# A change to a kernel

A Trainium2 kernel in Tile. Each change is traced through the code before it is run; then its result is given, and at the end why.

## The inputs

From the reference program:

~~~python
D_MODEL = 2048
BATCH = 1
SEQ = 256
DEPTH = 2
D_MIX = D_MODEL
HEAD_DIM = 128
D_ATTN = D_MIX // 2
D_GMLP = D_MIX - D_ATTN
N_HEADS = D_ATTN // HEAD_DIM
GMLP_GROUP = 128
N_GMLP_GROUPS = D_GMLP // GMLP_GROUP
CHUNK = 128
DILATED_PATTERNS = ((128, 1), (512, 4), (2048, 16))
BLK = 64
ROPE_THETA = 10000.0
D_FF = -(-(8 * D_MODEL) // (3 * 256)) * 256
D_IN = 3 * D_ATTN + 2 * D_GMLP
EPS = 1e-6
NEG = -1e30
kernel_name = "hybrid_dilated_attn_gmlp_encoder"
_drawn_inputs = setup_inputs
def setup_inputs(seed: int = 0) -> dict:
    key = jax.random.key(seed)
    ks = jax.random.split(key, 14)
    f32 = jnp.float32
    nrm = lambda k, shape, scale: jax.random.normal(k, shape, f32) * scale
    gain = lambda k, shape: 1.0 + 0.02 * jax.random.normal(k, shape, f32)
    return {
        "x": jax.random.normal(ks[0], (BATCH, SEQ, D_MODEL), f32),
        "norm1_g": gain(ks[1], (DEPTH, D_MODEL)),
        "w_in": nrm(ks[2], (DEPTH, D_MODEL, D_IN), D_MODEL ** -0.5),
        "gmlp_ln_g": gain(ks[3], (DEPTH, D_GMLP)),
        "w_spatial": nrm(ks[4], (DEPTH, N_GMLP_GROUPS, CHUNK, CHUNK), CHUNK ** -0.5),
        "b_spatial": gain(ks[5], (DEPTH, N_GMLP_GROUPS, CHUNK)),
        "mix_norm_attn_g": gain(ks[6], (DEPTH, D_ATTN)),
        "mix_norm_gmlp_g": gain(ks[7], (DEPTH, D_GMLP)),
        "w_out": nrm(ks[8], (DEPTH, D_MIX, D_MODEL), D_MIX ** -0.5),
        "norm2_g": gain(ks[9], (DEPTH, D_MODEL)),
        "w_gate": nrm(ks[10], (DEPTH, D_MODEL, D_FF), D_MODEL ** -0.5),
        "w_up": nrm(ks[11], (DEPTH, D_MODEL, D_FF), D_MODEL ** -0.5),
        "w_down": nrm(ks[12], (DEPTH, D_FF, D_MODEL), D_FF ** -0.5),
        "final_g": gain(ks[13], (D_MODEL,)),
    }
def setup_inputs(seed=0):
    import zlib
    import numpy as np
    out = dict(_drawn_inputs(seed))
    spreads = {}
    factors = {'gmlp_ln_g': 5.87,
     'b_spatial': 5.575,
     'mix_norm_attn_g': 3.695,
     'mix_norm_gmlp_g': 3.834,
     'norm2_g': 3.74,
     'final_g': 2.786}
    for name, (base, spread) in spreads.items():
        noise = np.random.default_rng([zlib.crc32(name.encode()), seed]).standard_normal(out[name].shape)
        drawn = base * np.exp(spread * noise) if base else spread * noise
        out[name] = __import__('jax').numpy.asarray(drawn.astype(out[name].dtype))
    for name, factor in factors.items():
        out[name] = (out[name] * factor).astype(out[name].dtype)
    return out
~~~

## The kernel

This version passes the check below.

~~~python
from contextlib import ExitStack
import concourse.bass as bass
import concourse.tile as tile
from concourse import mybir
from concourse._compat import with_exitstack
from concourse.masks import make_identity
F32 = mybir.dt.float32
F32R = mybir.dt.float32r
AF = mybir.ActivationFunctionType
ALU = mybir.AluOpType
AX = mybir.AxisListType
P = 128
D = 2048
SEQ = 256
DEPTH = 2
NT = SEQ // P
HD = 128
NH = 8
DA = NH * HD
DG = D - DA
NG = DG // P
DFF = 5632
DIN = 3 * DA + 2 * DG
NB = 512
KD = D // P
EPS = 1e-6
NEG = -1e30
SCALE = HD ** -0.5
KR = 4
GC = 2 * KD + 2 * 8
FF_PARTS = (6, 5)
CH = 1024
KCH = {"tok": 2, "feat": 4}
LA_DMA = 2
LA_SPLIT = 3
START = 2
WARM = 4
TAIL = 3
TERMS = ((0, 0), (0, 1), (1, 0))
W_IN = (("q", 0, 0), ("k", 2, 0), ("v", 4, 0), ("q", 1, 1), ("k", 3, 1), ("v", 5, 1),
        ("gv", 8, 0), ("gv", 9, 1), ("u", 6, 0), ("u", 7, 1))
def _units():
    for l in range(DEPTH):
        for what, blk, half in W_IN:
            yield l, "w_in", "tok", 0, KD, blk * NB, what, half
        for what, row, kt in (("oa", 0, NH), ("og", DA, NG)):
            for m in range(KD // 2):
                yield l, "w_out", "feat", row, kt, m * 2 * P, what, m
        j0 = 0
        for i, nj in enumerate(FF_PARTS):
            for m in range(2 * j0, 2 * (j0 + nj)):
                yield l, "w_gate", "feat", 0, KD, m * 2 * P, "gate", m
                yield l, "w_up", "feat", 0, KD, m * 2 * P, "up", m
            form, width = ("feat", 2 * P) if l + 1 < DEPTH else ("tok", NB)
            for m in range(D // width):
                yield l, "w_down", form, j0 * NB, nj * KR, m * width, f"down{i}", m
            j0 += nj
@with_exitstack
def encoder_kernel(ctx: ExitStack, tc: tile.TileContext, x, w, ws, lng, cols, fg, cs, msk, out):
    nc = tc.nc
    PSUM = bass.MemoryType.PSUM
    cpool = ctx.enter_context(tc.tile_pool(name="const", bufs=1))
    xpool = ctx.enter_context(tc.tile_pool(name="x", bufs=5))
    hpool = ctx.enter_context(tc.tile_pool(name="h", bufs=4))
    mpool = ctx.enter_context(tc.tile_pool(name="mf", bufs=6))
    rawp = ctx.enter_context(tc.tile_pool(name="raw", bufs=3))
    hip = ctx.enter_context(tc.tile_pool(name="hi", bufs=4))
    lop = ctx.enter_context(tc.tile_pool(name="lo", bufs=4))
    s4p = ctx.enter_context(tc.tile_pool(name="s4", bufs=4))
    s2p = ctx.enter_context(tc.tile_pool(name="s2", bufs=2))
    smp = ctx.enter_context(tc.tile_pool(name="small", bufs=4))
    mmp = ctx.enter_context(tc.tile_pool(name="mm", bufs=2, space=PSUM))
    sdp = ctx.enter_context(tc.tile_pool(name="sd", bufs=4, space=PSUM))
    ctx.enter_context(tc.manual_schedule())
    ident = cpool.tile([P, P], F32, name="ident")
    make_identity(nc, ident)
    ones = cpool.tile([P, P], F32, name="ones")
    nc.vector.memset(ones, 1.0)
    mhalf = cpool.tile([P, 1], F32, name="mhalf")
    nc.vector.memset(mhalf, -0.5)
    early = cpool.tile([P, 1], F32, name="early")
    nc.scalar.activation(out=early, in_=ones[:, :1], func=AF.Copy)
    warm = sdp.tile([P, P], F32, tag="sd", name="warm")
    for _ in range(WARM):
        nc.tensor.matmul(warm, lhsT=ident, rhs=ident, start=True, stop=True)
    xt = [xpool.tile([P, KR, SEQ], F32, tag="x", name=f"xt_{b}") for b in range(KD // KR)]
    colt = cpool.tile([P, DEPTH * (GC + NG)], F32, name="colt")
    cst = cpool.tile([P, NT, 2, HD], F32, name="cst")
    mskt = cpool.tile([P, NT, SEQ], F32, name="mskt")
    csr = cpool.tile([P, NT, 2, HD], F32, name="csr")
    def load_x(k0, k1):
        b = k0 // KR
        nc.sync.dma_start(out=xt[b][:, k0 - b * KR:k1 - b * KR, :], in_=x[:, k0:k1, :])
    def xpair(m):
        return xt[m // 2][:, 2 * (m % 2):2 * (m % 2) + 2, :]
    def gcol(l, which, k):
        return colt[:, l * GC + {"n1": 0, "a": KD, "g": KD + 8, "n2": KD + 16}[which] + k:][:, 0:1]
    def bcol(l, g):
        c = DEPTH * GC + l * NG + g
        return colt[:, c:c + 1]
    tasks = []
    state = {"slot": 0, "seq": 0}
    def spawn(gen, delay=0, cost=1):
        state["seq"] += 1
        tasks.append([state["slot"] + delay, state["seq"], gen, cost])
    def step(task):
        try:
            n = next(task[2])
            task[0] = state["slot"] + (n or 0)
        except StopIteration:
            tasks.remove(task)
    def run_side(limit=2):
        done = 0
        for task in sorted(tasks, key=lambda z: z[1]):
            if done >= limit:
                break
            if task[0] <= state["slot"]:
                step(task)
                done += task[3]
    def force(cond):
        while not cond():
            assert tasks, "nothing left to run"
            step(min(tasks, key=lambda z: (z[0], z[1])))
    class KTiles:
        def __init__(self, pool, tag, name):
            self.t = pool.tile([P, KR, 2, SEQ], F32R, tag=tag, name=name)
            self.ready = [False] * KR
        def part(self, hl, k, t):
            return self.t[:, k, hl, t * P:(t + 1) * P]
    def put_split(kt, k, src, g):
        hi = kt.t[:, k, 0, :]
        nc.scalar.activation(out=hi, in_=src, func=AF.Copy, scale=g)
        nc.vector.scalar_tensor_tensor(
            out=kt.t[:, k, 1, :], in0=src, scalar=g, in1=hi.bitcast(F32), op0=ALU.mult, op1=ALU.subtract
        )
        kt.ready[k] = True
    def put_split2(kt, k, src):
        hi = kt.t[:, k:k + 2, 0, :]
        nc.scalar.activation(out=hi, in_=src, func=AF.Copy)
        nc.vector.tensor_tensor(out=kt.t[:, k:k + 2, 1, :], in0=src, in1=hi.bitcast(F32), op=ALU.subtract)
        kt.ready[k] = kt.ready[k + 1] = True
    def split_evac(dst, src):
        hi, lo = (dst[:, i].rearrange("p a b -> p (a b)") for i in range(2))
        nc.scalar.activation(out=hi, in_=src, func=AF.Copy)
        nc.vector.tensor_tensor(out=lo, in0=src, in1=hi.bitcast(F32), op=ALU.subtract)
    def transposes(src, k, name):
        ps = sdp.tile([P, 2, NT, P], F32, tag="sd", name=name)
        for j in range(2):
            for t in range(NT):
                nc.tensor.transpose(ps[:, j, t, :], src[:, t, (k + j) * P:(k + j + 1) * P], ident)
        return ps
    def rstd_of(ss, n, name):
        r = smp.tile([P, NT], F32, tag="rstd", name=f"rstd_{name}", bufs=4)
        nc.vector.tensor_scalar(out=r, in0=ss, scalar1=1.0 / n, scalar2=EPS, op0=ALU.mult, op1=ALU.add)
        nc.gpsimd.tensor_tensor(out=r, in0=r, in1=mhalf.to_broadcast([P, NT]), op=ALU.pow)
        return r
    def rstd_over_features(sq, n, name):
        ps = sdp.tile([P, NT], F32, tag="sd", name=f"ss_{name}")
        for t in range(NT):
            nc.tensor.matmul(
                ps[:, t:t + 1], lhsT=sq[:, t * P:(t + 1) * P], rhs=ones[:, :1], start=True, stop=True
            )
        return rstd_of(ps, n, name)
    def to_row(r, name):
        diag = s2p.tile([P, NT, P], F32, tag="sm", name=f"diag_{name}")
        for t in range(NT):
            nc.vector.tensor_scalar(out=diag[:, t, :], in0=ident, scalar1=r[:, t:t + 1], scalar2=None, op0=ALU.mult)
        yield 1
        ps = sdp.tile([P, SEQ], F32, tag="sd", name=f"row_{name}")
        nc.tensor.matmul(ps, lhsT=ones, rhs=diag.rearrange("p t q -> p (t q)"), start=True, stop=True)
        row = smp.tile([P, SEQ], F32, tag="rb", name=f"rb_{name}", bufs=1)
        nc.scalar.activation(out=row, in_=ps, func=AF.Copy)
        return row
    class Norm:
        def __init__(self, l, which):
            self.l, self.which = l, which
            self.acc = s2p.tile([P, 2, SEQ], F32, tag="acc", name=f"acc_{which}_{l}", bufs=1)
            self.blocks = [None] * (KD // KR)
            self.n = 0
            self.rstd = None
        def put(self, m):
            l, w = self.l, self.which
            b, k = divmod(2 * m, KR)
            if self.blocks[b] is None:
                self.blocks[b] = KTiles(hpool, "h", f"h_{w}_{l}_{b}")
            for j in range(2):
                put_split(self.blocks[b], k + j, xt[b][:, k + j, :], gcol(l, w, 2 * m + j))
        def square(self, m):
            assert m == self.n
            if m == 0:
                nc.scalar.activation(out=self.acc, in_=xpair(m), func=AF.Square)
            else:
                sq = s2p.tile([P, 2, SEQ], F32, tag="junk", name=f"sq_{self.which}_{self.l}_{m}", bufs=1)
                nc.scalar.activation(out=sq, in_=xpair(m), func=AF.Square)
                nc.gpsimd.tensor_tensor(out=self.acc, in0=self.acc, in1=sq, op=ALU.add)
            self.n += 1
        def finish(self):
            name = f"{self.which}_{self.l}"
            a0 = self.acc[:, 0, :]
            nc.vector.tensor_tensor(out=a0, in0=a0, in1=self.acc[:, 1, :], op=ALU.add)
            yield 1
            r = rstd_over_features(a0, D, name)
            if self.which == "n2":
                yield 1
                r = yield from to_row(r, name)
            self.rstd = r
        def pair(self, m):
            self.square(m)
            yield 1
            self.put(m)
            if self.n == KD // 2:
                yield from self.finish()
        def early(self, m, wait):
            self.put(m)
            yield wait
            self.square(m)
            if self.n == KD // 2:
                yield 1
                yield from self.finish()
        def scale(self, t):
            force(lambda: self.rstd is not None)
            return self.rstd[:, t:t + 1]
        def row(self):
            force(lambda: self.rstd is not None)
            return self.rstd
        def lhs(self, k):
            force(lambda: self.blocks[k // KR] is not None and self.blocks[k // KR].ready[k % KR])
            return self.blocks[k // KR], k % KR
    class Mixer:
        def __init__(self, l, norm):
            self.l, self.norm = l, norm
            self.qk = {}
            self.done_heads = 0
            self.a = [None, None]
            self.g = [None, None]
            self.s2 = s2p.tile([P, SEQ], F32, tag="s2a", name=f"s2a_{l}", bufs=1)
            self.o = None
            self.ssg = smp.tile([P, NT, 2], F32, tag="ssg", name=f"ssg_{l}")
            self.v = [None, None]
            self.u = [None, None]
            self.gv = None
            self.csr = False
            self.gv_ready = False
        def load(self):
            l = self.l
            self.lng = s4p.tile([P, DG], F32, tag="s4", name=f"lng_{l}")
            self.ws = s4p.tile([P, NG, P], F32, tag="s4", name=f"ws_{l}")
            nc.sync.dma_start(out=self.ws, in_=ws[l])
            nc.sync.dma_start(out=self.lng, in_=lng[l:l + 1, :].to_broadcast([P, DG]))
            yield 0
        def rope(self, name, half, ps):
            if not self.csr:
                while self.norm.rstd is None:
                    yield 1
                for t in range(NT):
                    nc.vector.tensor_scalar(
                        out=csr[:, t], in0=cst[:, t], scalar1=self.norm.scale(t), scalar2=None, op0=ALU.mult
                    )
                self.csr = True
            dst = s4p.tile([P, NT, NB], F32, tag="s4", name=f"{name}n_{self.l}_{half}")
            for t in range(NT):
                src = ps[:, t].rearrange("p (h d) -> p h d", d=HD)
                a = dst[:, t, :].rearrange("p (h d) -> p h d", d=HD)
                b = s2p.tile([P, 4, HD], F32, tag="junk", name=f"rb_{name}_{self.l}_{half}_{t}", bufs=1)
                cos = csr[:, t:t + 1, 0, :].to_broadcast([P, 4, HD])
                h2 = HD // 2
                sn = csr[:, t:t + 1, 1, :]
                nc.vector.tensor_tensor(out=a, in0=src, in1=cos, op=ALU.mult)
                nc.vector.tensor_tensor(
                    out=b[:, :, :h2], in0=src[:, :, h2:], in1=sn[:, :, :h2].to_broadcast([P, 4, h2]), op=ALU.mult
                )
                nc.vector.tensor_tensor(
                    out=b[:, :, h2:], in0=src[:, :, :h2], in1=sn[:, :, h2:].to_broadcast([P, 4, h2]), op=ALU.mult
                )
                nc.vector.tensor_tensor(
                    out=dst[:, t, :], in0=dst[:, t, :], in1=b.rearrange("p h d -> p (h d)"), op=ALU.add
                )
                yield 1
            self.qk[name, half] = dst
            if name == "k":
                for h in range(4):
                    spawn(self.head(half * 4 + h), delay=2, cost=2)
        def value(self, half, ps):
            v = mpool.tile([P, 2, NT, NB], F32R, tag="mf", name=f"v_{self.l}_{half}")
            if half == 0:
                self.o = mpool.tile([P, NH, SEQ], F32, tag="mf", name=f"o_{self.l}")
            for t in range(NT):
                nc.scalar.activation(out=v[:, 0, t, :], in_=ps[:, t], func=AF.Copy, scale=self.norm.scale(t))
                nc.vector.scalar_tensor_tensor(
                    out=v[:, 1, t, :], in0=ps[:, t], scalar=self.norm.scale(t), in1=v[:, 0, t, :].bitcast(F32),
                    op0=ALU.mult, op1=ALU.subtract,
                )
            self.v[half] = v
        def head(self, h):
            l = self.l
            half, hh = divmod(h, 4)
            q, k = self.qk["q", half], self.qk["k", half]
            ps = sdp.tile([P, 2, NT, P], F32, tag="sd", name=f"qkp_{l}_{h}")
            for i, src in enumerate((q, k)):
                for t in range(NT):
                    nc.tensor.transpose(ps[:, i, t, :], src[:, t, hh * HD:(hh + 1) * HD], ident)
            qkT = s2p.tile([P, 2, 2, SEQ], F32R, tag="qkT", name=f"qkT_{l}_{h}")
            split_evac(qkT, ps.rearrange("p a t q -> p (a t q)"))
            yield 2
            sp = sdp.tile([P, NT, SEQ], F32, tag="sd", name=f"sp_{l}_{h}")
            for t in range(NT):
                for n, (a, b) in enumerate(TERMS):
                    nc.tensor.matmul(
                        sp[:, t, :], lhsT=qkT[:, a, 0, t * P:(t + 1) * P], rhs=qkT[:, b, 1, :],
                        start=(n == 0), stop=(n == len(TERMS) - 1),
                    )
            sm = s2p.tile([P, NT, SEQ], F32, tag="sm", name=f"sm_{l}_{h}")
            nc.vector.scalar_tensor_tensor(
                out=sm.rearrange("p t k -> p (t k)"), in0=sp.rearrange("p t k -> p (t k)"), scalar=SCALE,
                in1=mskt.rearrange("p t k -> p (t k)"), op0=ALU.mult, op1=ALU.add,
            )
            mx = smp.tile([P, NT], F32, tag="mx", name=f"mx_{l}_{h}")
            nc.vector.tensor_reduce(out=mx, in_=sm, axis=AX.X, op=ALU.max, negate=True)
            den = smp.tile([P, NT], F32, tag="den", name=f"den_{l}_{h}")
            for t in range(NT):
                nc.scalar.activation(
                    out=sm[:, t, :], in_=sm[:, t, :], func=AF.Exp, bias=mx[:, t:t + 1], accum_out=den[:, t:t + 1]
                )
            rden = smp.tile([P, NT], F32, tag="rden", name=f"rden_{l}_{h}")
            nc.vector.reciprocal(out=rden, in_=den)
            for t in range(NT):
                nc.vector.tensor_scalar(
                    out=sm[:, t, :], in0=sm[:, t, :], scalar1=rden[:, t:t + 1], scalar2=None, op0=ALU.mult
                )
            yield 3
            pt = sdp.tile([P, NT, NT, P], F32, tag="sd", name=f"ptp_{l}_{h}")
            for c in range(NT):
                for t in range(NT):
                    nc.tensor.transpose(pt[:, c, t, :], sm[:, t, c * P:(c + 1) * P], ident)
            pT = s2p.tile([P, 2, NT, SEQ], F32R, tag="pT", name=f"pT_{l}_{h}")
            split_evac(pT, pt.rearrange("p c t q -> p (c t q)"))
            yield 2
            while self.v[half] is None:
                yield 1
            v = self.v[half]
            op = sdp.tile([P, SEQ], F32, tag="sd", name=f"op_{l}_{h}")
            for c in range(NT):
                for n, (a, b) in enumerate(TERMS):
                    nc.tensor.matmul(
                        op, lhsT=v[:, a, c, hh * HD:(hh + 1) * HD], rhs=pT[:, b, c, :],
                        start=(c == 0 and n == 0), stop=(c == NT - 1 and n == len(TERMS) - 1),
                    )
            nc.scalar.activation(out=self.o[:, h, :], in_=op, func=AF.Copy, scale=gcol(l, "a", h))
            if self.done_heads == 0:
                nc.scalar.activation(out=self.s2, in_=op, func=AF.Square)
            else:
                sq = s2p.tile([P, SEQ], F32, tag="junk", name=f"sqa_{l}_{h}", bufs=1)
                nc.scalar.activation(out=sq, in_=op, func=AF.Square)
                nc.vector.tensor_tensor(out=self.s2, in0=self.s2, in1=sq, op=ALU.add)
            self.done_heads += 1
            if self.done_heads == NH:
                yield 2
                r = rstd_over_features(self.s2, DA, f"a_{l}")
                yield 1
                r = yield from to_row(r, f"a_{l}")
                for b in range(2):
                    self.a[b] = KTiles(mpool, "mf", f"a_{l}_{b}")
                    for k in range(0, KR, 2):
                        yield 1
                        src = self.o[:, b * KR + k:b * KR + k + 2, :]
                        nc.vector.tensor_tensor(
                            out=src, in0=src, in1=r.rearrange("p (a t) -> p a t", a=1).to_broadcast([P, 2, SEQ]), op=ALU.mult
                        )
                        put_split2(self.a[b], k, src)
        def gate_v(self, half, ps):
            if self.gv is None:
                self.gv = mpool.tile([P, NT, DG], F32, tag="mf", name=f"gv_{self.l}")
                self.bn = smp.tile([P, NT, 2, 6], F32, tag="bn", name=f"bn_{self.l}", bufs=1)
            for t in range(NT):
                dst = self.gv[:, t, half * NB:(half + 1) * NB]
                nc.scalar.activation(out=dst, in_=ps[:, t], func=AF.Gelu, scale=self.norm.scale(t))
                nc.vector.bn_stats(out=self.bn[:, t, half, :], in_=dst)
            if half == 1:
                spawn(self.layernorm())
        def layernorm(self):
            l = self.l
            mv = smp.tile([P, NT, 2], F32, tag="mv", name=f"mv_{l}", bufs=1)
            for t in range(NT):
                nc.vector.bn_aggr(out=mv[:, t, :], in_=self.bn[:, t])
            ve = smp.tile([P, NT], F32, tag="ve", name=f"ve_{l}", bufs=1)
            nc.vector.tensor_scalar(out=ve, in0=mv[:, :, 1], scalar1=EPS, scalar2=None, op0=ALU.add)
            r = smp.tile([P, NT], F32, tag="lnr", name=f"lnr_{l}", bufs=1)
            nc.gpsimd.tensor_tensor(out=r, in0=ve, in1=mhalf.to_broadcast([P, NT]), op=ALU.pow)
            yield 1
            for t in range(NT):
                nc.vector.tensor_scalar(
                    out=self.gv[:, t, :], in0=self.gv[:, t, :], scalar1=mv[:, t, 0:1], scalar2=r[:, t:t + 1],
                    op0=ALU.subtract, op1=ALU.mult,
                )
                nc.vector.tensor_tensor(out=self.gv[:, t, :], in0=self.gv[:, t, :], in1=self.lng, op=ALU.mult)
                yield 1
            yield 1
            self.gv_ready = True
        def gate_u(self, half, ps):
            u = s4p.tile([P, NT, NB], F32, tag="s4", name=f"u_{self.l}_{half}")
            for t in range(NT):
                nc.scalar.activation(out=u[:, t, :], in_=ps[:, t], func=AF.Gelu, scale=self.norm.scale(t))
            spawn(self.gating(half, u))
        def gating(self, half, u):
            l = self.l
            while not self.gv_ready:
                yield 1
            for g0 in (0, 2):
                mp = sdp.tile([P, 2, NT, P], F32, tag="sd", name=f"mix_{l}_{half}_{g0}")
                for j in range(2):
                    g = half * 4 + g0 + j
                    nc.tensor.matmul(
                        mp[:, j], lhsT=self.ws[:, g, :], rhs=self.gv[:, :, g * P:(g + 1) * P], start=True, stop=True
                    )
                for j in range(2):
                    g = half * 4 + g0 + j
                    uu = u[:, :, (g0 + j) * P:(g0 + j + 1) * P]
                    nc.vector.scalar_tensor_tensor(
                        out=uu, in0=mp[:, j], scalar=bcol(l, g), in1=uu, op0=ALU.add, op1=ALU.mult
                    )
                yield 1
            for t in range(NT):
                junk = s2p.tile([P, NB], F32, tag="junk", name=f"junkg_{l}_{half}_{t}", bufs=1)
                nc.scalar.activation(out=junk, in_=u[:, t, :], func=AF.Square, accum_out=self.ssg[:, t, half:half + 1])
            self.u[half] = u
            if half == 0:
                return
            tot = smp.tile([P, NT], F32, tag="totg", name=f"totg_{l}")
            nc.vector.tensor_tensor(out=tot, in0=self.ssg[:, :, 0], in1=self.ssg[:, :, 1], op=ALU.add)
            r = rstd_of(tot, DG, f"g_{l}")
            yield 1
            for b, u in enumerate(self.u):
                for t in range(NT):
                    nc.scalar.activation(out=u[:, t, :], in_=u[:, t, :], func=AF.Copy, scale=r[:, t:t + 1])
                yield 2
                kt = KTiles(mpool, "mf", f"g_{l}_{b}")
                self.g[b] = kt
                for k in (0, 2):
                    ps = transposes(u, k, f"tpg_{l}_{b}_{k}")
                    yield 1
                    for j in range(2):
                        put_split(kt, k + j, ps[:, j].rearrange("p t q -> p (t q)"), gcol(l, "g", b * KR + k + j))
        def lhs_a(self, k):
            force(lambda: self.a[k // KR] is not None and self.a[k // KR].ready[k % KR])
            return self.a[k // KR], k % KR
        def lhs_g(self, k):
            force(lambda: self.g[k // KR] is not None and self.g[k // KR].ready[k % KR])
            return self.g[k // KR], k % KR
    def add_halves(m, ps):
        xb = xpair(m)
        for i in range(2):
            nc.vector.tensor_tensor(out=xb, in0=ps[:, :, i * SEQ:(i + 1) * SEQ], in1=xb, op=ALU.add)
    class Ffn:
        def __init__(self, l, norm):
            self.l, self.norm = l, norm
            self.blocks = {}
            self.nat = None
        def scaled(self, what, m, ps):
            t = s4p.tile([P, 2, 2, SEQ], F32, tag="s4", name=f"{what}_{self.l}_{m}")
            rb = self.norm.row().rearrange("p (a t) -> p a t", a=1).to_broadcast([P, 4, SEQ])
            nc.vector.tensor_tensor(
                out=t.rearrange("p f a t -> p (f a) t"), in0=ps.rearrange("p f (a t) -> p (f a) t", a=2), in1=rb,
                op=ALU.mult,
            )
            return t
        def gate(self, m, ps):
            t = self.scaled("gt", m, ps)
            sil = s2p.tile([P, 2, SEQ], F32, tag="sm", name=f"sil_{self.l}_{m}")
            nc.vector.tensor_tensor(out=sil, in0=t[:, :, 0, :], in1=t[:, :, 1, :], op=ALU.add)
            nc.scalar.activation(out=sil, in_=sil, func=AF.Silu)
            self.sil = sil
        def up(self, m, ps):
            t = self.scaled("up", m, ps)
            ff = t[:, :, 0, :]
            nc.vector.tensor_tensor(out=ff, in0=ff, in1=t[:, :, 1, :], op=ALU.add)
            nc.vector.tensor_tensor(out=ff, in0=ff, in1=self.sil, op=ALU.mult)
            j, k = divmod(2 * m, KR)
            if j not in self.blocks:
                self.blocks[j] = KTiles(mpool, "mf", f"ff_{self.l}_{j}")
            put_split2(self.blocks[j], k, ff)
        def lhs(self, k):
            j = k // KR
            force(lambda: j in self.blocks and self.blocks[j].ready[k % KR])
            return self.blocks[j], k % KR
        def turn(self):
            self.nat = []
            for b in range(D // NB):
                nat = xpool.tile([P, NT, NB], F32, tag="x", name=f"xn_{b}")
                for t in range(NT):
                    ps = sdp.tile([P, KR, P], F32, tag="sd", name=f"tpx_{b}_{t}")
                    for k in range(KR):
                        nc.tensor.transpose(ps[:, k, :], xt[b][:, k, t * P:(t + 1) * P], ident)
                    yield 1
                    nc.scalar.activation(out=nat[:, t, :], in_=ps.rearrange("p k d -> p (k d)"), func=AF.Copy)
                self.nat.append(nat)
                yield 1
        def down(self, n, ps, ts=range(NT)):
            force(lambda: self.nat is not None and len(self.nat) > n)
            for t in ts:
                xb = self.nat[n][:, t, :]
                nc.vector.tensor_tensor(out=xb, in0=ps[:, t], in1=xb, op=ALU.add)
    class Final:
        def __init__(self, nat):
            self.nat = nat
            self.ss = smp.tile([P, NT, D // NB], F32, tag="ssx", name="ss_f", bufs=1)
            self.fg = hpool.tile([P, D], F32, tag="h", name="fg")
            nc.sync.dma_start(out=self.fg, in_=fg.to_broadcast([P, D]))
            self.pre = smp.tile([P, NT], F32, tag="pre", name="pre_f", bufs=1)
        def square(self, b, t):
            junk = s2p.tile([P, NB], F32, tag="junk", name=f"junk_f_{b}_{t}", bufs=1)
            nc.scalar.activation(
                out=junk, in_=self.nat[b][:, t, :], func=AF.Square, accum_out=self.ss[:, t, b:b + 1]
            )
        def block(self, b):
            for t in range(NT):
                self.square(b, t)
            for t in range(NT):
                xb = self.nat[b][:, t, :]
                nc.vector.tensor_tensor(out=xb, in0=xb, in1=self.fg[:, b * NB:(b + 1) * NB], op=ALU.mult)
            if b == D // NB - 2:
                tot = smp.tile([P, NT], F32, tag="tot", name="tot_f", bufs=1)
                nc.vector.tensor_reduce(out=tot, in_=self.ss[:, :, :b + 1], axis=AX.X, op=ALU.add)
                nc.vector.tensor_scalar(
                    out=self.pre, in0=tot, scalar1=1.0 / D, scalar2=EPS, op0=ALU.mult, op1=ALU.add
                )
            yield 0
        def last(self, t):
            n = D // NB - 1
            self.square(n, t)
            ms = smp.tile([P, 1], F32, tag="msf", name=f"ms_f_{t}", bufs=2)
            nc.vector.tensor_scalar(
                out=ms, in0=self.ss[:, t, n:n + 1], scalar1=1.0 / D, scalar2=self.pre[:, t:t + 1],
                op0=ALU.mult, op1=ALU.add,
            )
            r = smp.tile([P, 1], F32, tag="rf", name=f"r_f_{t}", bufs=2)
            nc.gpsimd.tensor_tensor(out=r, in0=ms, in1=mhalf, op=ALU.pow)
            for b in range(n + 1):
                sl = slice(b * NB, (b + 1) * NB)
                xb = self.nat[b][:, t, :]
                if b == n:
                    nc.vector.scalar_tensor_tensor(
                        out=xb, in0=xb, scalar=r, in1=self.fg[:, sl], op0=ALU.mult, op1=ALU.mult
                    )
                elif b == 1:
                    nc.scalar.activation(out=xb, in_=xb, func=AF.Copy, scale=r)
                else:
                    nc.vector.tensor_scalar(out=xb, in0=xb, scalar1=r, scalar2=None, op0=ALU.mult)
                nc.sync.dma_start(out=out[t * P:(t + 1) * P, sl], in_=xb)
    norms, mixers, ffns = {}, {}, {}
    final = None
    last_part = f"down{len(FF_PARTS) - 1}"
    def before(l, what, idx):
        nonlocal final
        if (what, idx) == ("q", 0):
            mixers[l] = Mixer(l, norms["n1", l])
        elif (what, idx) == ("gv", 0):
            spawn(mixers[l].load())
        elif (what, idx) == ("og", 0):
            norms["n2", l] = Norm(l, "n2")
        elif (what, idx) == ("gate", 0):
            ffns[l] = Ffn(l, norms["n2", l])
            if l + 1 == DEPTH:
                spawn(ffns[l].turn(), delay=8)
        elif (what, idx) == (last_part, 0):
            if l + 1 < DEPTH:
                norms["n1", l + 1] = Norm(l + 1, "n1")
            else:
                final = Final(ffns[l].nat)
    def lhs(l, what, idx, k):
        if what == "oa":
            return mixers[l].lhs_a(k)
        if what == "og":
            return mixers[l].lhs_g(k)
        if what in ("gate", "up"):
            return norms["n2", l].lhs(k)
        if what.startswith("down"):
            return ffns[l].lhs(sum(FF_PARTS[:int(what[4:])]) * KR + k)
        return norms["n1", l].lhs(k)
    def done(l, what, idx, ps, ts=range(NT)):
        if what in ("q", "k"):
            spawn(mixers[l].rope(what, idx, ps))
        elif what == "v":
            mixers[l].value(idx, ps)
        elif what == "gv":
            mixers[l].gate_v(idx, ps)
        elif what == "u":
            mixers[l].gate_u(idx, ps)
        elif what in ("oa", "og"):
            add_halves(idx, ps)
            if what == "og":
                spawn(norms["n2", l].pair(idx), delay=1)
        elif what == "gate":
            ffns[l].gate(idx, ps)
        elif what == "up":
            ffns[l].up(idx, ps)
        elif l + 1 < DEPTH:
            add_halves(idx, ps)
            if what == last_part:
                spawn(norms["n1", l + 1].pair(idx), delay=1)
        else:
            ffns[l].down(idx, ps, ts)
            if what == last_part:
                if idx < D // NB - 1:
                    spawn(final.block(idx), delay=2)
                else:
                    for t in ts:
                        final.last(t)
    units = list(_units())
    chunks = [(u, k) for u, un in enumerate(units) for k in range(0, un[4], KCH[un[2]])]
    raw_t, hl_t = {}, {}
    pos = {"dma": 0, "split": 0}
    def dma_to(i):
        while pos["dma"] <= min(i, len(chunks) // 2 - 1):
            r = pos["dma"]
            t = rawp.tile([P, 2, CH], F32, tag="raw", name=f"raw_{r}")
            if r < START:
                for c in range(2):
                    nc.sync.dma_start(out=t[:, c], in_=w[r, :, c])
                    if r == 0 and c == 0:
                        load_x(2, KR)
            else:
                nc.sync.dma_start(out=t, in_=w[r])
            raw_t[r] = t
            pos["dma"] += 1
    def split_to(i):
        while pos["split"] <= min(i, len(chunks) - 1):
            c = pos["split"]
            src = raw_t[c // 2][:, c % 2]
            hi = hip.tile([P, CH], F32R, tag="hi", name=f"hi_{c}")
            lo = lop.tile([P, CH], F32R, tag="lo", name=f"lo_{c}")
            pieces = 2 if c == 0 else 1
            for p in range(pieces):
                sl = slice(p * CH // pieces, (p + 1) * CH // pieces)
                nc.scalar.activation(out=hi[:, sl], in_=src[:, sl], func=AF.Copy)
                nc.vector.tensor_tensor(out=lo[:, sl], in0=src[:, sl], in1=hi[:, sl].bitcast(F32), op=ALU.subtract)
            kc = KCH[units[chunks[c][0]][2]]
            hl_t[c] = tuple(z.rearrange("p (k n) -> p k n", k=kc) for z in (hi, lo))
            if c % 2:
                del raw_t[c // 2]
            pos["split"] += 1
    norms["n1", 0] = Norm(0, "n1")
    load_x(0, 2)
    nc.sync.dma_start(out=colt, in_=cols)
    for b in range(KD // KR):
        dma_to(b)
        if b + 1 < KD // KR:
            load_x((b + 1) * KR, (b + 2) * KR)
    nc.sync.dma_start(out=cst, in_=cs)
    nc.sync.dma_start(out=mskt, in_=msk)
    first = [norms["n1", 0].early(m, 5) for m in range(KD // 2)]
    next(first[0])
    split_to(0)
    next(first[1])
    for m, gen in enumerate(first):
        spawn(gen, delay=m + 3 if m < 2 else m - 2)
    ps, ready = None, []
    for i, (u, k0) in enumerate(chunks):
        state["slot"] = i
        l, _, form, _, kt, _, what, idx = units[u]
        dma_to(i // 2 + LA_DMA)
        split_to(i + min(LA_SPLIT, 1 + i // 2))
        if k0 == 0:
            before(l, what, idx)
            ps = mmp.tile([P, 2, NB], F32, tag="mm", name=f"mm_{u}")
        acts = [lhs(l, what, idx, k0 + j) for j in range(KCH[form])]
        ready.append((k0, acts, hl_t.pop(i)))
        if i + 1 < len(chunks) and i >= len(chunks) - TAIL:
            continue
        for t in range(2):
            for k1, acts, wt in ready:
                for j, (a, ka) in enumerate(acts):
                    k = k1 + j
                    if form == "tok":
                        for n, (hl, wl) in enumerate(TERMS):
                            nc.tensor.matmul(
                                ps[:, t], lhsT=a.part(hl, ka, t), rhs=wt[wl][:, j, :],
                                start=(k == 0 and n == 0), stop=(k == kt - 1 and n == len(TERMS) - 1),
                            )
                        continue
                    lo_first = k == kt - 1
                    for wl in (1, 0) if lo_first else (0, 1):
                        nc.tensor.matmul(
                            ps[:, t, :SEQ if wl else 2 * SEQ], lhsT=wt[wl][:, j, t * P:(t + 1) * P],
                            rhs=a.t[:, ka, 0, :] if wl else a.t[:, ka].rearrange("p a t -> p (a t)"),
                            start=(k == 0 and wl == 0), stop=(lo_first and wl == 0),
                        )
            if i + 1 == len(chunks):
                done(l, what, idx, ps, (t,))
        ready.clear()
        if k0 + KCH[form] == kt and i + 1 < len(chunks):
            done(l, what, idx, ps)
        run_side()
    force(lambda: not tasks)
_NAMES = ["x", "w", "ws", "lng", "cols", "fg", "cs", "msk"]
def _stream(np, weights):
    parts = []
    for l, name, form, row, kt, col, _, _ in _units():
        kc = KCH[form]
        n = CH // kc
        a = weights[name][l, row:row + kt * P, col:col + n].reshape(kt // kc, kc, P, n)
        parts.append(a.transpose(0, 2, 1, 3).reshape(kt // kc, P, CH))
    a = np.concatenate(parts)
    return a.reshape(len(a) // 2, 2, P, CH).transpose(0, 2, 1, 3)
def _constants(np):
    pos = np.arange(SEQ, dtype=np.float32)
    inv = np.float32(10000.0) ** (-np.arange(0, HD, 2, dtype=np.float32) / np.float32(HD))
    ang = (pos[:, None] * inv[None, :].astype(np.float32)).astype(np.float32)
    cos, sin = np.cos(ang), np.sin(ang)
    cs = np.stack([np.concatenate([cos, cos], 1), np.concatenate([-sin, sin], 1)], 1).astype(np.float32)
    cs = cs.reshape(NT, P, 2, HD).transpose(1, 0, 2, 3)
    i = np.arange(SEQ)
    d = i[None, :] - i[:, None]
    count = np.zeros((SEQ, SEQ), np.int64)
    for window, dil in ((128, 1), (512, 4), (2048, 16)):
        side = window // (2 * dil)
        count += (d % dil == 0) & (np.abs(d) // dil <= side)
    m = np.where(count > 0, np.log(np.maximum(count, 1)), NEG).astype(np.float32)
    m = m.reshape(NT, P, SEQ).transpose(1, 0, 2)
    return np.ascontiguousarray(cs), np.ascontiguousarray(m)
def kernel(x, norm1_g, w_in, gmlp_ln_g, w_spatial, b_spatial, mix_norm_attn_g, mix_norm_gmlp_g, w_out,
           norm2_g, w_gate, w_up, w_down, final_g):
    import numpy as np
    import concourse.bacc as bacc
    from concourse.bass_utils import run_bass_kernel_spmd
    f = lambda a: np.asarray(a)
    x, w_spatial, final_g = f(x), f(w_spatial), f(final_g)
    per = [np.concatenate([f(g)[l].reshape(-1, P).T for g in (norm1_g, mix_norm_attn_g, mix_norm_gmlp_g, norm2_g)], 1)
           for l in range(DEPTH)]
    per += [f(b_spatial)[l].T for l in range(DEPTH)]
    cs, msk = _constants(np)
    data = {
        "x": x.reshape(SEQ, KD, P).transpose(2, 1, 0),
        "w": _stream(np, {"w_in": f(w_in), "w_out": f(w_out), "w_gate": f(w_gate), "w_up": f(w_up), "w_down": f(w_down)}),
        "ws": w_spatial.transpose(0, 3, 1, 2),
        "lng": f(gmlp_ln_g),
        "cols": np.concatenate(per, 1),
        "fg": final_g.reshape(1, D),
        "cs": cs,
        "msk": msk,
    }
    nc = bacc.Bacc("TRN2", target_bir_lowering=False, num_devices=1)
    arrays, args = {}, []
    for name in _NAMES:
        a = np.ascontiguousarray(data[name])
        arrays[f"in_{name}"] = a
        args.append(nc.dram_tensor(f"in_{name}", a.shape, mybir.dt.from_np(a.dtype), kind="ExternalInput").ap())
    args.append(nc.dram_tensor("out_0", (SEQ, D), F32, kind="ExternalOutput").ap())
    with tile.TileContext(nc) as tc:
        encoder_kernel(tc, *args)
    r = run_bass_kernel_spmd(nc, [arrays], core_ids=[0])
    return r.results[0]["out_0"].reshape(1, SEQ, D)
~~~

## The check

Each version is built for the chip and then run in the instruction-level simulator with its race detector on. The run must end, and the outputs must be finite and agree with the reference within bounds. A version can fail by a data race, a semaphore race, a deadlock, NaN or inf, wrong values, a read of memory that it has not written, or a refusal by the build. The simulator fills memory that was never written with NaN and refuses most reads of bytes that still belong to an earlier tile. Tile gives a tile its slot at its first write; tiles of one tag take their slots in the order in which the code first writes them, while other ready work may be reordered; a deadlock over slots is found when the kernel is built.

## Change 1, to the kernel above

~~~diff
--- before.py
+++ after.py
@@ -28,21 +28,25 @@
 SCALE = HD ** -0.5
 KR = 4
 GC = 2 * KD + 2 * 8
-FF_PARTS = (6, 5)
+FF_PARTS = (4, 4, 3)
 CH = 1024
 KCH = {"tok": 2, "feat": 4}
-LA_DMA = 2
+LA_DMA = 3
 LA_SPLIT = 3
 START = 2
 WARM = 4
 TAIL = 3
 TERMS = ((0, 0), (0, 1), (1, 0))
-W_IN = (("q", 0, 0), ("k", 2, 0), ("v", 4, 0), ("q", 1, 1), ("k", 3, 1), ("v", 5, 1),
-        ("gv", 8, 0), ("gv", 9, 1), ("u", 6, 0), ("u", 7, 1))
+W_IN = tuple(
+    [("v", "tok", 2 * DA + i * NB, i) for i in range(2)]
+    + [(what, "feat", c + m * 2 * P, m) for m in range(NH // 2) for what, c in (("q", 0), ("k", DA))]
+    + [("gv", "tok", 3 * DA + DG + i * NB, i) for i in range(2)]
+    + [("u", "tok", 3 * DA + i * NB, i) for i in range(2)]
+)
 def _units():
     for l in range(DEPTH):
-        for what, blk, half in W_IN:
-            yield l, "w_in", "tok", 0, KD, blk * NB, what, half
+        for what, form, col, idx in W_IN:
+            yield l, "w_in", form, 0, KD, col, what, idx
         for what, row, kt in (("oa", 0, NH), ("og", DA, NG)):
             for m in range(KD // 2):
                 yield l, "w_out", "feat", row, kt, m * 2 * P, what, m
@@ -62,8 +66,8 @@
     cpool = ctx.enter_context(tc.tile_pool(name="const", bufs=1))
     xpool = ctx.enter_context(tc.tile_pool(name="x", bufs=5))
     hpool = ctx.enter_context(tc.tile_pool(name="h", bufs=4))
-    mpool = ctx.enter_context(tc.tile_pool(name="mf", bufs=6))
-    rawp = ctx.enter_context(tc.tile_pool(name="raw", bufs=3))
+    mpool = ctx.enter_context(tc.tile_pool(name="mf", bufs=5))
+    rawp = ctx.enter_context(tc.tile_pool(name="raw", bufs=4))
     hip = ctx.enter_context(tc.tile_pool(name="hi", bufs=4))
     lop = ctx.enter_context(tc.tile_pool(name="lo", bufs=4))
     s4p = ctx.enter_context(tc.tile_pool(name="s4", bufs=4))
@@ -85,9 +89,9 @@
         nc.tensor.matmul(warm, lhsT=ident, rhs=ident, start=True, stop=True)
     xt = [xpool.tile([P, KR, SEQ], F32, tag="x", name=f"xt_{b}") for b in range(KD // KR)]
     colt = cpool.tile([P, DEPTH * (GC + NG)], F32, name="colt")
-    cst = cpool.tile([P, NT, 2, HD], F32, name="cst")
+    cst = cpool.tile([P, 2, SEQ], F32, name="cst")
     mskt = cpool.tile([P, NT, SEQ], F32, name="mskt")
-    csr = cpool.tile([P, NT, 2, HD], F32, name="csr")
+    csr = cpool.tile([P, 2, SEQ], F32, name="csr")
     def load_x(k0, k1):
         b = k0 // KR
         nc.sync.dma_start(out=xt[b][:, k0 - b * KR:k1 - b * KR, :], in_=x[:, k0:k1, :])
@@ -100,9 +104,9 @@
         return colt[:, c:c + 1]
     tasks = []
     state = {"slot": 0, "seq": 0}
-    def spawn(gen, delay=0, cost=1):
+    def spawn(gen, delay=0, cost=1, rank=1):
         state["seq"] += 1
-        tasks.append([state["slot"] + delay, state["seq"], gen, cost])
+        tasks.append([state["slot"] + delay, (rank, state["seq"]), gen, cost])
     def step(task):
         try:
             n = next(task[2])
@@ -177,7 +181,7 @@
             self.acc = s2p.tile([P, 2, SEQ], F32, tag="acc", name=f"acc_{which}_{l}", bufs=1)
             self.blocks = [None] * (KD // KR)
             self.n = 0
-            self.rstd = None
+            self.rstd = self.rb = None
         def put(self, m):
             l, w = self.l, self.which
             b, k = divmod(2 * m, KR)
@@ -199,11 +203,9 @@
             a0 = self.acc[:, 0, :]
             nc.vector.tensor_tensor(out=a0, in0=a0, in1=self.acc[:, 1, :], op=ALU.add)
             yield 1
-            r = rstd_over_features(a0, D, name)
-            if self.which == "n2":
-                yield 1
-                r = yield from to_row(r, name)
-            self.rstd = r
+            self.rstd = rstd_over_features(a0, D, name)
+            yield 1
+            self.rb = yield from to_row(self.rstd, name)
         def pair(self, m):
             self.square(m)
             yield 1
@@ -221,8 +223,8 @@
             force(lambda: self.rstd is not None)
             return self.rstd[:, t:t + 1]
         def row(self):
-            force(lambda: self.rstd is not None)
-            return self.rstd
+            force(lambda: self.rb is not None)
+            return self.rb
         def lhs(self, k):
             force(lambda: self.blocks[k // KR] is not None and self.blocks[k // KR].ready[k % KR])
             return self.blocks[k // KR], k % KR
@@ -248,39 +250,37 @@
             nc.sync.dma_start(out=self.ws, in_=ws[l])
             nc.sync.dma_start(out=self.lng, in_=lng[l:l + 1, :].to_broadcast([P, DG]))
             yield 0
-        def rope(self, name, half, ps):
+        def rope(self, name, m, ps):
+            s = s2p.tile([P, 2, SEQ], F32, tag="rp", name=f"s_{name}_{self.l}_{m}", bufs=3)
+            nc.scalar.activation(out=s, in_=ps[:, :, SEQ:], func=AF.Copy)
+            nc.vector.tensor_tensor(out=s, in0=ps[:, :, :SEQ], in1=s, op=ALU.add)
+            spawn(self.turn(name, m, s), rank=0)
+        def turn(self, name, m, s):
+            while self.norm.rb is None:
+                yield 1
             if not self.csr:
-                while self.norm.rstd is None:
-                    yield 1
-                for t in range(NT):
-                    nc.vector.tensor_scalar(
-                        out=csr[:, t], in0=cst[:, t], scalar1=self.norm.scale(t), scalar2=None, op0=ALU.mult
-                    )
+                nc.vector.tensor_tensor(
+                    out=csr, in0=cst, in1=self.norm.rb.rearrange("p (a t) -> p a t", a=1).to_broadcast([P, 2, SEQ]), op=ALU.mult
+                )
                 self.csr = True
-            dst = s4p.tile([P, NT, NB], F32, tag="s4", name=f"{name}n_{self.l}_{half}")
-            for t in range(NT):
-                src = ps[:, t].rearrange("p (h d) -> p h d", d=HD)
-                a = dst[:, t, :].rearrange("p (h d) -> p h d", d=HD)
-                b = s2p.tile([P, 4, HD], F32, tag="junk", name=f"rb_{name}_{self.l}_{half}_{t}", bufs=1)
-                cos = csr[:, t:t + 1, 0, :].to_broadcast([P, 4, HD])
-                h2 = HD // 2
-                sn = csr[:, t:t + 1, 1, :]
-                nc.vector.tensor_tensor(out=a, in0=src, in1=cos, op=ALU.mult)
-                nc.vector.tensor_tensor(
-                    out=b[:, :, :h2], in0=src[:, :, h2:], in1=sn[:, :, :h2].to_broadcast([P, 4, h2]), op=ALU.mult
-                )
-                nc.vector.tensor_tensor(
-                    out=b[:, :, h2:], in0=src[:, :, :h2], in1=sn[:, :, h2:].to_broadcast([P, 4, h2]), op=ALU.mult
-                )
-                nc.vector.tensor_tensor(
-                    out=dst[:, t, :], in0=dst[:, t, :], in1=b.rearrange("p h d -> p (h d)"), op=ALU.add
-                )
-                yield 1
-            self.qk[name, half] = dst
+            a = s2p.tile([P, 2, SEQ], F32, tag="rp", name=f"ra_{name}_{self.l}_{m}", bufs=3)
+            b = s2p.tile([P, 2, SEQ], F32, tag="rp", name=f"rb_{name}_{self.l}_{m}", bufs=3)
+            cos, sin = csr[:, 0:1, :], csr[:, 1:2, :]
+            nc.gpsimd.tensor_tensor(out=a, in0=s, in1=cos.to_broadcast([P, 2, SEQ]), op=ALU.mult)
+            h = HD // 2
+            for to, of in ((slice(0, h), slice(h, HD)), (slice(h, HD), slice(0, h))):
+                nc.vector.tensor_tensor(out=b[to], in0=s[of], in1=sin[of].to_broadcast([h, 2, SEQ]), op=ALU.mult)
+            yield 1
+            nc.vector.tensor_tensor(out=a, in0=a, in1=b, op=ALU.add)
+            dst = s4p.tile([P, 2, 2, SEQ], F32R, tag="s4", name=f"{name}T_{self.l}_{m}")
+            split_evac(dst, a.rearrange("p f t -> p (f t)"))
+            self.qk[name, m] = dst
             if name == "k":
-                for h in range(4):
-                    spawn(self.head(half * 4 + h), delay=2, cost=2)
+                for f in range(2):
+                    spawn(self.head(2 * m + f), delay=2, cost=2)
         def value(self, half, ps):
+            while self.norm.rstd is None:
+                yield 1
             v = mpool.tile([P, 2, NT, NB], F32R, tag="mf", name=f"v_{self.l}_{half}")
             if half == 0:
                 self.o = mpool.tile([P, NH, SEQ], F32, tag="mf", name=f"o_{self.l}")
@@ -290,23 +290,18 @@
                     out=v[:, 1, t, :], in0=ps[:, t], scalar=self.norm.scale(t), in1=v[:, 0, t, :].bitcast(F32),
                     op0=ALU.mult, op1=ALU.subtract,
                 )
+                yield 1
             self.v[half] = v
         def head(self, h):
             l = self.l
+            m, f = divmod(h, 2)
             half, hh = divmod(h, 4)
-            q, k = self.qk["q", half], self.qk["k", half]
-            ps = sdp.tile([P, 2, NT, P], F32, tag="sd", name=f"qkp_{l}_{h}")
-            for i, src in enumerate((q, k)):
-                for t in range(NT):
-                    nc.tensor.transpose(ps[:, i, t, :], src[:, t, hh * HD:(hh + 1) * HD], ident)
-            qkT = s2p.tile([P, 2, 2, SEQ], F32R, tag="qkT", name=f"qkT_{l}_{h}")
-            split_evac(qkT, ps.rearrange("p a t q -> p (a t q)"))
-            yield 2
+            q, k = self.qk["q", m], self.qk["k", m]
             sp = sdp.tile([P, NT, SEQ], F32, tag="sd", name=f"sp_{l}_{h}")
             for t in range(NT):
                 for n, (a, b) in enumerate(TERMS):
                     nc.tensor.matmul(
-                        sp[:, t, :], lhsT=qkT[:, a, 0, t * P:(t + 1) * P], rhs=qkT[:, b, 1, :],
+                        sp[:, t, :], lhsT=q[:, a, f, t * P:(t + 1) * P], rhs=k[:, b, f, :],
                         start=(n == 0), stop=(n == len(TERMS) - 1),
                     )
             sm = s2p.tile([P, NT, SEQ], F32, tag="sm", name=f"sm_{l}_{h}")
@@ -551,9 +546,9 @@
     last_part = f"down{len(FF_PARTS) - 1}"
     def before(l, what, idx):
         nonlocal final
-        if (what, idx) == ("q", 0):
+        if (what, idx) == ("v", 0):
             mixers[l] = Mixer(l, norms["n1", l])
-        elif (what, idx) == ("gv", 0):
+        elif (what, idx) == ("gv", 1):
             spawn(mixers[l].load())
         elif (what, idx) == ("og", 0):
             norms["n2", l] = Norm(l, "n2")
@@ -578,9 +573,9 @@
         return norms["n1", l].lhs(k)
     def done(l, what, idx, ps, ts=range(NT)):
         if what in ("q", "k"):
-            spawn(mixers[l].rope(what, idx, ps))
+            mixers[l].rope(what, idx, ps)
         elif what == "v":
-            mixers[l].value(idx, ps)
+            spawn(mixers[l].value(idx, ps), rank=0)
         elif what == "gv":
             mixers[l].gate_v(idx, ps)
         elif what == "u":
@@ -662,6 +657,7 @@
         if k0 == 0:
             before(l, what, idx)
             ps = mmp.tile([P, 2, NB], F32, tag="mm", name=f"mm_{u}")
+            bank = [ps, mmp.tile([P, 2, NB], F32, tag="mm", name="mm_end") if u + 1 == len(units) else ps]
         acts = [lhs(l, what, idx, k0 + j) for j in range(KCH[form])]
         ready.append((k0, acts, hl_t.pop(i)))
         if i + 1 < len(chunks) and i >= len(chunks) - TAIL:
@@ -673,7 +669,7 @@
                     if form == "tok":
                         for n, (hl, wl) in enumerate(TERMS):
                             nc.tensor.matmul(
-                                ps[:, t], lhsT=a.part(hl, ka, t), rhs=wt[wl][:, j, :],
+                                bank[t][:, t], lhsT=a.part(hl, ka, t), rhs=wt[wl][:, j, :],
                                 start=(k == 0 and n == 0), stop=(k == kt - 1 and n == len(TERMS) - 1),
                             )
                         continue
@@ -685,7 +681,7 @@
                             start=(k == 0 and wl == 0), stop=(lo_first and wl == 0),
                         )
             if i + 1 == len(chunks):
-                done(l, what, idx, ps, (t,))
+                done(l, what, idx, bank[t], (t,))
         ready.clear()
         if k0 + KCH[form] == kt and i + 1 < len(chunks):
             done(l, what, idx, ps)
@@ -706,8 +702,7 @@
     inv = np.float32(10000.0) ** (-np.arange(0, HD, 2, dtype=np.float32) / np.float32(HD))
     ang = (pos[:, None] * inv[None, :].astype(np.float32)).astype(np.float32)
     cos, sin = np.cos(ang), np.sin(ang)
-    cs = np.stack([np.concatenate([cos, cos], 1), np.concatenate([-sin, sin], 1)], 1).astype(np.float32)
-    cs = cs.reshape(NT, P, 2, HD).transpose(1, 0, 2, 3)
+    cs = np.stack([np.concatenate([cos, cos], 1).T, np.concatenate([sin, -sin], 1).T], 1).astype(np.float32)
     i = np.arange(SEQ)
     d = i[None, :] - i[:, None]
     count = np.zeros((SEQ, SEQ), np.int64)
~~~

### Trace

1. The diff in order.
- `FF_PARTS` becomes (4,4,3) and `LA_DMA` 3.
- `W_IN` becomes v (tok), q/k (feat, 256 columns), gv, u.
- Pool `mf` goes 6→5 and `raw` 3→4.
- `cst`/`csr` become [P,2,SEQ].
- `spawn` gains `rank`.
- `Norm` gains `rb`, and n1 now also runs `to_row` (tags `sm`, `rb`, `sd`).
- `rope` is rewritten as `rope` plus `turn` (tag `rp`, 3 bufs; `s4` destinations in F32R).
- `value` becomes a generator.
- `head` loses its transposes of q and k and tag `qkT`.
- `before` triggers move.
- The last unit gets a second `mm` tile.
- `cs` is transposed, with the sine signs reversed.

2. Stream count. Per layer w_in has 6×8+8×4=80 chunks, as before, and w_out has 32. Gate/up has 22×2×4=176. Down has 8×11=88 in layer 0 and 4×22=88 in layer 1. The total is even, so `reshape(len(a) // 2, 2, P, CH)` holds. Columns: v 2048+512i, q 256m, k 1024+256m, gv 4096+512i, u 3072+512i. These match old blocks 4/5, 0/1, 2/3, 8/9 and 6/7.

3. Do four raw slots serve lookahead 3? The preload writes raw_0..3, one slot each. At chunk i, raw i//2+3 reuses the slot of raw i//2-1, whose chunks are ≤ i-1. `split_to` issued those splits earlier. No circular wait.

4. Space per partition. `mf` -8 KiB, `raw` +8 KiB, `qkT` -8 KiB, `rp` +3×2 KiB; `s4` tiles remain 4 KiB and `cst`/`csr` keep their size. Net is -2 KiB, so it fits where the former version fitted. PSUM: `mm` 2×2 banks plus `sd` 4 makes 8.

5. Does the deferred `value` pin an `mm` slot too long? By hand for layer 0: early tasks put m2..m7 at slots 0..5, and square m0 at 3, m1 at 4, m2 at 5, m3 at 6, m4 at 7. `value(0)` is spawned at 7 and polls at rank 0, taking one of the two places. m5, m6 and m7 square at 8, 9, 10. `finish` adds at 11, sets `rstd` at 12, writes diag at 13 and the row at 14. `value(0)` reads PSUM at 13 and 14; `value(1)` at 15 and 16. q0 opens the first `mm` slot at 16, k0 the second at 20. Both reuses follow their readers in code order.

6. The same in layer 1: pair 7 starts one slot after the last down unit S, so `rstd` comes at about S+3 and `rb` at S+5. `value(0)` appears at S+8. Nothing waits.

7. Tag `rp`: if `s_q` and `s_k` were both live, `b` could never get a slot. q0 is done at 19; `turn` has rank 0 and `rb` exists, so `a` and `b` are written at 19 and consumed at 20. `s_k` is first written at 23, when `s_q` has had all its reads. Middle: q2 is done at 35, finished at 36, next `s` at 39. Last: k3 at 47/48. Only three tiles are live at once.

8. Tag `s4`, four slots, eight q/k tiles per layer. k0's destination is written at 24, and heads 0 and 1 issue their score matmuls at 26 and 27. qT_2 is written at 36 and kT_2 at 40, after those reads. Heads 2,3 read at 34,35, before qT_3 at 44. Heads 6,7 read at 50,51. `load` is spawned at 56; head 7 costs 2 there, so `load` runs at 57.

9. Could `layernorm` read `self.lng` before `load` binds it? `layernorm` is spawned at 63 and `load` ran at 57, so the attribute and the DMA precede it. u_0 and u_1 then take the remaining two `s4` slots.

10. Tags `sm`, `rb`: each pair of heads holds two `sm` tiles. Heads 0,1 transpose theirs at 29,30, and head 2 writes at 34. The n1 diag is written in the v phase, where no head runs. The n1 row is read by the single csr multiply at 19; the attention row is written at 60. The n2_0 row's last reader is the last `up`, before n1_1's row. One `rb` buffer suffices.

11. Tag `mf`, five slots: v0, o, v1, gv and a0 (written at 61) fill it. a1 at 63 takes a slot freed by v, since head 7 finished its v reads at 56. g0/g1 come after `gating` has read gv, leaving o,a0,a1,g0,g1 at most. FFN parts hold 4, 4 and 3 blocks, each consumed by its down units before the next part's first `up`. Fits.

12. Rotary values. `s` is hi-part plus lo-part products of [feature, head, token], with only one PSUM input in the add. Rows 0–63: x1·cos + s[64:]·sin[64:], where sin[64:] = -sin; rows 64–127: x2·cos + x1·(+sin). This equals the old formula. `csr` carries rstd per token through `rb`, once for each of q and k. `h` carries the gain.

13. Operand rules. In `b[to]`, both SBUF inputs start at partition `of` (64 and 64, then 0 and 0), so they share a quadrant, which the Trainium skill's Vector page asks for; only the output is elsewhere. The two writes cover all 128 rows of `b` before `a + b`. GpSimd reads only SBUF (`s`, `csr`). Shapes [64,2,256] agree with `to_broadcast([h, 2, SEQ])`.

14. Scores: `lhsT=q[:, a, f, ...]`, `rhs=k[:, b, f, :]` with a, b as hi/lo matches `split_evac`'s `dst[:, i]`. Head h = 2m+f has columns 128h, and v's half is h//4. Correct pairing.

15. Tail. The last unit has 12 k-tiles, 6 chunks; `continue` skips `run_side` for two of the last three. `final.block(2)` is spawned at len-7 with delay 2, and runs at len-5, before the skip, so `self.pre` exists for `last`. `mm_end` takes the slot of the previous unit, whose adds are already issued. `bank[t][:, t]` is written and read with the same t, so the unwritten halves are never read.

16. Helpers: `min` and `sorted` compare tuples with unique sequence numbers. `Norm.scale` inside `value` is called with `rstd` set, so it steps no generator recursively.

17. Weighing: no fault was found. The riskiest new access is the three-slot `rp` ring, closed by `spawn(self.turn(name, m, s), rank=0)` running in the same slot with `rb` already written. Next is the partition-shifted write `b[to]`, closed by equal input starts. The forecast is that the version passes.

Verdict before the run: it passes the check (chance of passing: 86 in 100).

### Result

The version passed the check.

## Why change 1 passed

A near version deadlocked:

~~~text
DeadlockException: Deadlock detected!
Tile raw_26_1455 (needed by I-1456, InstDMACopy from kernel.py::617) is waiting for a slot of tag 'raw' of pool 'raw' (bufs=3); all of that tag's slots are held by raw_23_1257, raw_24_1323, raw_25_1374.
Tile rb_k_0_2_1314 (needed by I-1316, InstTensorTensor from kernel.py::272) is waiting for a slot of tag 'rp' of pool 's2' (bufs=3); all of that tag's slots are held by ra_k_0_2_1313, s_k_0_2_1184, s_q_0_3_1310.
If the tiles on a line above must be live at the same time, raise bufs= for their tag or give some of them another tag.
  line 743, in kernel: with tile.TileContext(nc) as tc:
~~~

From that version to this one:

~~~diff
--- before.py
+++ after.py
@@ -29,8 +29,8 @@
 KR = 4
 GC = 2 * KD + 2 * 8
-FF_PARTS = (6, 5)
+FF_PARTS = (4, 4, 3)
 CH = 1024
 KCH = {"tok": 2, "feat": 4}
-LA_DMA = 2
+LA_DMA = 3
 LA_SPLIT = 3
 START = 2
@@ -67,6 +67,6 @@
     xpool = ctx.enter_context(tc.tile_pool(name="x", bufs=5))
     hpool = ctx.enter_context(tc.tile_pool(name="h", bufs=4))
-    mpool = ctx.enter_context(tc.tile_pool(name="mf", bufs=6))
-    rawp = ctx.enter_context(tc.tile_pool(name="raw", bufs=3))
+    mpool = ctx.enter_context(tc.tile_pool(name="mf", bufs=5))
+    rawp = ctx.enter_context(tc.tile_pool(name="raw", bufs=4))
     hip = ctx.enter_context(tc.tile_pool(name="hi", bufs=4))
     lop = ctx.enter_context(tc.tile_pool(name="lo", bufs=4))
@@ -105,7 +105,7 @@
     tasks = []
     state = {"slot": 0, "seq": 0}
-    def spawn(gen, delay=0, cost=1):
+    def spawn(gen, delay=0, cost=1, rank=1):
         state["seq"] += 1
-        tasks.append([state["slot"] + delay, state["seq"], gen, cost])
+        tasks.append([state["slot"] + delay, (rank, state["seq"]), gen, cost])
     def step(task):
         try:
@@ -255,5 +255,5 @@
             nc.scalar.activation(out=s, in_=ps[:, :, SEQ:], func=AF.Copy)
             nc.vector.tensor_tensor(out=s, in0=ps[:, :, :SEQ], in1=s, op=ALU.add)
-            spawn(self.turn(name, m, s))
+            spawn(self.turn(name, m, s), rank=0)
         def turn(self, name, m, s):
             while self.norm.rb is None:
@@ -576,5 +576,5 @@
             mixers[l].rope(what, idx, ps)
         elif what == "v":
-            spawn(mixers[l].value(idx, ps))
+            spawn(mixers[l].value(idx, ps), rank=0)
         elif what == "gv":
             mixers[l].gate_v(idx, ps)
~~~

The easiest place to break is tag `rp` (`bufs=3`). `rope` writes `s`, then `turn` writes `a` and `b`. So a new `s` may be first written only after the previous `turn` has written all its tiles, otherwise `s`, the next `s` and `a` fill the tag and `b` never gets a slot.

The line that holds this is `spawn(self.turn(name, m, s), rank=0)`. `run_side` sorts on `z[1]`, now `(rank, seq)`, so `turn` goes before the cost 2 heads, and once `rb` exists it writes `a` and `b` in the slot where its unit ended. In layer 0, k2 ends at chunk 39, its add and split come at 40, and q3's `s` is written at 43.

The near version sorts by `seq` alone. Older head tasks cost 2 against `limit=2`: counted by hand, heads 2 and 3 take slots 39 to 42, so k2's `turn` first runs at 43, after q3's `s` is written there. Its message lists `s_k_0_2_1184`, `s_q_0_3_1310` and `ra_k_0_2_1313` as holders while `rb_k_0_2_1314` waits: q3's `s` came before k2's `turn`. The `raw` line is likely the consequence, a load stuck behind the same jam; a fourth `raw` slot alone would not free `rp`.

The slot rule comes from the task's statement of Tile and the message. The build found this cycle, so that version gave no program for a chip.

The trace in hindsight. Step 7 decided it: it asked whether two `s` tiles could leave `b` without a slot and closed it with `rank=0`. The near version's message shows that very holding pattern, one `turn` short of `b`. Recounting its slots gives the same numbers: 19/20, 23, 35/36, 39, 47/48. Steps 5 and 8 supply what it needs, `rb` at 14 and the heads' cost. The pass settles the open doubts on `mf` at five slots and on `raw` at four, when the kernel is built, and on the rotary signs, in the simulator only.

To carry over. When deferred tasks share a small slot ring with an immediate producer, simulate the side scheduler with its limit and costs, and check that each task writes its last ring tile before the producer's next first write.
